# A change to a kernel

A Trainium2 kernel in raw Bass. Each change is traced through the code before it is run; then its result is given, and at the end why.

## The inputs

From the reference program:

~~~python
D_MODEL = 1024
BATCH = 1
SEQ = 1024
DEPTH = 1
HEAD_DIM = 64
A_Q_HEADS = 8
A_KV_HEADS = 2
A_WIDTH = A_Q_HEADS * HEAD_DIM
A_KV_WIDTH = A_KV_HEADS * HEAD_DIM
WINDOW = 128
BLOCK = 128
B_WIDTH = 256
B_BLOCKS = 4
B_BLOCK_DIM = B_WIDTH // B_BLOCKS
CONV_WIDTH = 4
LRU_C = 8.0
C_HEADS = 4
C_WIDTH = C_HEADS * HEAD_DIM
DECAY_RANK = 32
AICL_RANK = 32
VRES_RANK = 16
C_SHIFT_WIDTH = 3 * C_WIDTH + DECAY_RANK + AICL_RANK
GN_EPS = 64e-5
D_MIX = A_WIDTH + B_WIDTH + C_WIDTH
SPLIT_SIZES = (A_WIDTH, A_KV_WIDTH, A_KV_WIDTH, A_WIDTH,
               B_WIDTH, B_WIDTH,
               C_SHIFT_WIDTH, C_WIDTH)
D_IN = sum(SPLIT_SIZES)
LN_EPS = 1e-5
ALPHA = (2 * DEPTH) ** 0.25
BETA = (8 * DEPTH) ** -0.25
_first_inputs = first_inputs
_narrow_inputs = first_inputs
DEPTH_2 = 2
N_A = DEPTH_2 // 2
N_B = DEPTH_2 - N_A
N_META = 16
POOL_WINDOWS = (2, 4, 8, 16)
N_POOL_GROUPS = len(POOL_WINDOWS)
POOL_GROUP_DIM = D_MODEL // N_POOL_GROUPS
N_HEADS = 8
QK_NOPE_DIM = 128
def setup_inputs(seed=0):
    out = dict(first_inputs(seed))
    for name, value in second_inputs(seed + 1).items():
        if name != "x":
            out[name + "_2"] = value
    return out
def setup_inputs(seed=0):
    import zlib
    import numpy as np
    out = dict(_drawn_inputs(seed))
    spreads = {}
    factors = {'attn_sinks': 3.326,
     'meta_tokens_2': 3.48,
     'a_norm_2': 3.158,
     'a_scale_2': 3.119,
     'b_norm_2': 8.0,
     'b_q_norm_2': 8.0,
     'kv_norm_2': 8.0,
     'kv_lat_norm_2': 8.0,
     'router_g_bias_2': 22.047,
     'router_e_bias_2': 6.861}
    for name, (base, spread) in spreads.items():
        noise = np.random.default_rng([zlib.crc32(name.encode()), seed]).standard_normal(out[name].shape)
        drawn = base * np.exp(spread * noise) if base else spread * noise
        out[name] = __import__('jax').numpy.asarray(drawn.astype(out[name].dtype))
    for name, factor in factors.items():
        out[name] = (out[name] * factor).astype(out[name].dtype)
    return out
~~~

## The kernel

This version passes the check below. Parts that the changes do not touch are left out, as marked.

~~~python
from contextlib import ExitStack
import numpy as np
import concourse.bass as bass
from concourse import mybir
F32 = mybir.dt.float32
I32 = mybir.dt.int32
U32 = mybir.dt.uint32
ALU = mybir.AluOpType
ACT = mybir.ActivationFunctionType
AX = mybir.AxisListType
P = 128
D = 1024
KD = D // P
T = 1024
NT = T // P
HD = 64
# ... lines 17 to 20 left out
EXP_HALF = float(np.exp(-0.5))
CH = 64
N_META = 16
L = T + N_META
# ... lines 25 to 52 left out
    def __init__(self, sem, base=0):
        self.sem, self.base, self.n = sem, base, base
    def after(self, count):
        return Signal(self.sem, self.base + count)
    def up(self):
        self.n += 1
        return self.sem, 1
    def at(self, n):
        return self.sem, self.base + n
    def last(self):
        return self.sem, self.n
class Landed:
    def __init__(self, sem):
        self.sem, self.n = sem, 0
# ... lines 67 to 69 left out
    def last(self):
        return self.sem, self.n
class Banks:
    def __init__(self, banks, made, emptied, order):
        self.made, self.emptied = made, emptied
        self.bank, self._full, self._empty, self._before = {}, {}, {}, {}
        counts = {k: s.base for k, s in emptied.items()}
        keys = []
        for q, (key, engine) in enumerate(order):
# ... lines 79 to 85 left out
        self.totals = [made.at(len(keys))] + [(s.sem, counts[k]) for k, s in emptied.items()]
# ... lines 87 to 90 left out
    def free(self, key):
        return self._before[key]
    def fill(self, key):
        up = self.made.up()
        assert (up[0], self.made.n) == self._full[key], key
        return up
    def full(self, key):
        return self._full[key]
    def drain(self, key, engine):
        up = self.emptied[engine].up()
        assert (up[0], self.emptied[engine].n) == self._empty[key], key
        return up
    def empty(self, key):
        return self._empty[key]
# ... lines 105 to 111 left out
def bc_last(ap, n):
    return ap.unsqueeze(2).to_broadcast([ap.shape[0], ap.shape[1], n])
def four(ap):
    return ap.rearrange("p (a b) -> p a b", a=4)
def two(ap, n):
    return ap[:, 0:2 * n].rearrange("p (a b) -> p a b", a=2)
def half_cols(half):
    return slice(512 * half, 512 * half + 512)
def build(nc, io):
    ctx = ExitStack()
    with ctx:
        def signal(name):
            return Signal(ctx.enter_context(nc.semaphore(name)))
        def landed(name):
            return Landed(ctx.enter_context(nc.semaphore("dma_" + name)))
        V, S, G = signal("dve_own"), signal("act_own"), signal("pool_own")
        ARENA = 53200
        arena = ctx.enter_context(nc.sbuf_tensor("arena", [P, ARENA], F32))
        psum = ctx.enter_context(nc.psum_tensor("psum", [P, 8 * 512], F32))
        banks = [psum[:, 512 * i:512 * (i + 1)] for i in range(8)]
        top = [0]
        def take(*dims):
            n = int(np.prod(dims))
            o = top[0]
            top[0] += n + (n % 2)
            assert top[0] <= ARENA, (top[0], dims)
            v = arena[:, o:o + n]
            if len(dims) == 2:
                v = v.rearrange("p (a b) -> p a b", a=dims[0])
            if len(dims) == 3:
                v = v.rearrange("p (a b c) -> p a b c", a=dims[0], b=dims[1])
            return v
        def mm(e, out, lhsT, rhs, start, stop):
            return e.matmul(out, lhsT, rhs, start=start, stop=stop, skip_group_check=True)
        def wait_all(e, points):
            for point in points:
                e.wait_ge(*point)
        xn_dram = nc.dram_tensor("xn_rows", (L, D), F32, kind="Internal").ap()
        y_dram = nc.dram_tensor("expert_rows", (SLOTS, D), F32, kind="Internal").ap()
        ident = take(P)
# ... lines 152 to 154 left out
        eps_ln, eps_gn, eps_rms, eps_kk = take(1), take(1), take(1), take(1)
        ones = take(P)
        pair_ones = take(P)
# ... lines 158 to 172 left out
        def pool_constants(e):
            e.memset(ident, 0.0).then_inc(*G.up())
# ... lines 175 to 178 left out
            keep(e, ident, ident, [[-1, P]], 0, 1, ALU.not_equal, 1.0).then_inc(*G.up())
            same_block(e, pair_ones, HD).then_inc(*constants.up())
            e.memset(zero_rows, 0.0).then_inc(*constants.up())
        m_const, m_zero = constants.at(1), constants.at(2)
        def col(name, i=0, rows=P):
            c = CHAN_AT[name] + i
            return chan[0:rows, c:c + 1]
        h_at = top[0]
        h = take(NS, D)
        top[0] = h_at
        w_bufs = [take(KD, 512) for _ in range(2)]
        top[0] = h_at + NS * D
        xT = take(KD, T)
        yT = take(KD, T)
        base_b1 = top[0]
# ... lines 194 to 197 left out
        LOADS = ["q", "kv", "ga", "rk", "vwa", "lru", "gc"]
        m_w = {name: d_win[i % 2].nth() for i, name in enumerate(LOADS)}
        w_view = {name: w_bufs[i % 2].rearrange("p a b -> p (a b)")[:, 0:KD * WIDTH[name]].rearrange("p (a b) -> p a b", a=KD)
                  for i, name in enumerate(LOADS)}
        top[0] = base_b1
        rkv = take(6, T + 2)
        wa = take(T + 2)
        xb = take(2, T + 4)
# ... lines 206 to 208 left out
        top[0] = base_swa
# ... lines 210 to 222 left out
        proj += [("lru", 256 + P * j, P, half, "gate", 4 + j) for j in range(2) for half in range(2)]
        proj += [("gc", P * j, P, half, "gate", 6 + j) for j in range(2) for half in range(2)]
        gates_in = [n for n, p in enumerate(proj) if p[4] == "gate"]
        first_of = {p[0]: n for n, p in reversed(list(enumerate(proj)))}
        last_of = {p[0]: n for n, p in enumerate(proj)}
        last_half = {p[4:6]: n for n, p in enumerate(proj)}
        pj = Banks(banks[6:], signal("projected"), {"V": signal("projected_out_v"), "S": signal("projected_out_s")},
                   [(n, "V" if p[4] in ("k", "gate") else "S") for n, p in enumerate(proj)])
        sigmoid_in = signal("gate_sigmoid")
        order = []
        for i in range(NT):
            order += [(("x", i, 0), "S"), (("x", i, 1), "V")]
        order += [(("v", g), "S") for g in range(2)]
        for d, n in turns(NT, 4):
            if d == 3:
                order.append((("pv", n), "V"))
            elif d == 2:
                order += [(("tr", n, b), "S" if b % 2 else "V") for b in range(4)]
            elif d == 0:
                order += [(("sc", n, b), "V") for b in range(4)]
        sw = Banks(banks[:6], signal("swa"), {"V": signal("swa_out_v"), "S": signal("swa_out_s")}, order)
        row_max, exps, normed, band_in = signal("swa_max"), signal("swa_exp"), signal("swa_probs"), signal("band")
        band = take(2, P)
        sink_row, sink = take(AH), take(AH)
        d_sink = landed("sinks")
        m_sink = d_sink.nth()
        ORDER = [0, 2, 1, 3, 4, 6, 5, 7]
# ... lines 250 to 255 stand in the diff
        lru_x, lru_s = signal("lru_softplus_in"), signal("lru_softplus_exp")
        def window_cols(n):
            c0 = 0 if n else P
# ... lines 259 to 275 stand in the diff
                return
            e.wait_ge(*pj.full(n))
            ps = pj.bank[n][0:width, :]
            if kind == "gate":
                g = gates_in.index(n)
                if g >= 2:
                    e.wait_ge(*pj.empty(gates_in[g - 2]))
                e.activation(sig[g % 2], ps, ACT.Sigmoid).then_inc(*sigmoid_in.up())
                return
            c = 512 * half
            out, scale = {"q": lambda: (qT[:, j, c:c + 512], HD ** -0.5), "rkv": lambda: (rkv[:, j, 1 + c:513 + c], 1.0),
                          "wa": lambda: (wa[0:64, 1 + c:513 + c], 1.0), "xb": lambda: (xb[:, j, 3 + c:515 + c], 1.0)}[kind]()
            e.activation(out, ps, ACT.Copy, bias=0.0, scale=scale).then_inc(*pj.drain(n, "S"))
        def dve_project(e, n):
            _, _, _, half, kind, j = proj[n]
            ps = pj.bank[n]
            if kind == "k":
                e.wait_ge(*pj.full(n))
                for kv in range(AKV):
                    for dst in range(2):
                        i = e.tensor_copy(kd[64 * dst:64 * dst + 64, kv, half_cols(half)], ps[64 * kv:64 * kv + 64, :])
                        i.then_inc(*(pj.drain(n, "V") if (kv, dst) == (1, 1) else V.up()))
            if kind == "gate":
                g = gates_in.index(n)
                e.wait_ge(*sigmoid_in.at(g + 1))
                e.tensor_tensor(yT[:, j, half_cols(half)], ps, sig[g % 2], ALU.mult).then_inc(*pj.drain(n, "V"))
# ... lines 302 to 327 left out
        def act_first(e):
            for half in range(2):
                for i in range(4 * half, 4 * half + 4):
                    key = ("x", i, 0)
                    e.wait_ge(*sw.full(key))
                    e.activation(xT[:, 0:4, P * i:P * (i + 1)], four(sw.bank[key]), ACT.Copy, bias=0.0).then_inc(*sw.drain(key, "S"))
                if half == 0:
                    e.wait_ge(*lru_x.at(1))
                    e.activation(e_, ab, ACT.Exp, scale=-1.0).then_inc(*lru_s.up())
                for n in range(4 * half, 4 * half + 4):
                    act_project(e, n)
            for g in range(2):
                key = ("v", g)
                e.wait_ge(*sw.full(key))
                e.activation(v_tok[:, 4 * g:4 * g + 4, :], four(sw.bank[key]), ACT.Copy, bias=0.0).then_inc(*sw.drain(key, "S"))
            for n in range(10, N_EARLY):
                act_project(e, n)
        def dve_first(e):
            for i in range(NT):
                key = ("x", i, 1)
                e.wait_ge(*sw.full(key))
                e.tensor_copy(xT[:, 4:8, P * i:P * (i + 1)], four(sw.bank[key])).then_inc(*sw.drain(key, "V"))
# ... lines 350 to 353 left out
        def dve_softplus(e):
# ... lines 355 to 364 left out
            e.reciprocal(s_, s_).then_inc(*V.up())
# ... lines 366 to 391 left out
        def dve_shift(e, kind, j):
# ... lines 393 to 395 left out
            e.wait_ge(*pj.empty(last_half[kind, j]))
# ... lines 397 to 407 left out
        def pe_swa(e):
            for d, n in turns(NT, 4):
# ... lines 410 to 434 left out
                elif d == 0:
                    for f in fills_at(n):
                        pe_project(e, f)
                    if n == 0:
                        e.wait_ge(*pj.empty(7))
                        e.wait_ge(*pj.empty(9))
# ... lines 441 to 455 left out
        def act_swa(e):
            e.wait_ge(*m_fill)
            for d, n in turns(NT, 4):
                if d == 2:
                    for b in (1, 3):
# ... lines 461 to 465 left out
                        e.activation(dst, src, ACT.Copy, bias=0.0).then_inc(*sw.drain(key, "S"))
# ... lines 467 to 469 left out
                elif d == 0:
# ... lines 471 to 475 left out
                    for j in range(AH):
                        e.activation(pm[:, j, c0:], pm[:, j, c0:], ACT.Exp, bias=nm[:, j:j + 1], accum_out=rs[:, j:j + 1]).then_inc(*S.up())
                    e.wait_ge(*row_max.at(2 * n + 2))
                    e.activation(es, es, ACT.Exp).then_inc(*exps.up())
                    if n == NT - 2:
                        e.wait_ge(*shifted.at(5))
                        e.activation(wa[0:32, 1:T + 1], wa[0:32, 1:T + 1], ACT.Tanh).then_inc(*tanh_in.up())
        def dve_swa(e):
            e.wait_ge(*m_fill)
            e.memset(xb[:, :, 0:3], 0.0).then_inc(*V.up())
            e.memset(rkv[:, :, 0:1], 0.0).then_inc(*V.up())
            e.memset(wa[0:64, 0:1], 0.0).then_inc(*V.up())
# ... lines 488 to 492 left out
            for d, n in turns(NT, 4):
                pm, pt, (mx, nm, rs, es, den, rden) = Pm[n % 2], PT[n % 2], st[n % 3]
                c0, _, wd = window_cols(n)
                if d == 3:
                    key = ("pv", n)
                    e.wait_ge(*sw.full(key))
                    if n == 0:
                        e.wait_ge(*pj.empty(N_EARLY - 1))
                    y = yT[:, 0:4, P * n:P * (n + 1)]
                    e.tensor_tensor(y, four(sw.bank[key]), y, ALU.mult).then_inc(*sw.drain(key, "V"))
# ... lines 503 to 509 left out
                        e.tensor_copy(dst, src).then_inc(*sw.drain(key, "V"))
                elif d == 1:
# ... lines 512 to 514 left out
                    e.reciprocal(rden, den).then_inc(*V.up())
                    e.wait_ge(*V.last())
                    e.tensor_tensor(pm[:, :, c0:], pm[:, :, c0:], bc_last(rden, wd), ALU.mult).then_inc(*normed.up())
# ... lines 518 to 542 left out
        def sp_first(e):
# ... lines 544 to 549 left out
            e.wait_ge(*pj.full(last_of["q"]))
# ... lines 551 to 556 left out
            for name, before in (("rk", None), ("vwa", "ga"), ("lru", "rk"), ("gc", "vwa")):
                if before:
                    e.wait_ge(*pj.full(last_of[before]))
                e.dma_start(w_view[name], io["w_in_" + name]).then_inc(d_win[LOADS.index(name) % 2].sem, 16)
        after_swa = sw.totals + [(shifted.sem, 7), (tanh_in.sem, 1), (row_max.sem, 2 * NT), (exps.sem, NT), (normed.sem, NT)]
        top[0] = base_swa + 2 * T
        kk, Lc, av, Ep = (take(2, T) for _ in range(4))
        base_tmp = top[0]
        sgm, Em = take(2, T), take(2, T)
# ... lines 566 to 582 stand in the diff
        mN, id64, mT3, mU3 = take(CH), take(CH), take(3, CH), take(3, CH)
        wa_d, wx_d = take(2, P), take(2, P)
        assert top[0] <= base_xb
        d_w2, d_lru = landed("w2a2"), landed("lru_w")
        m_w2 = d_w2.nth()
# ... lines 588 to 611 stand in the diff
                rows = slice(0, 32) if what == "w" else slice(32, 64)
# ... lines 613 to 618 stand in the diff
                e.wait_ge(*lru_c.at(j + 1))
                for what, wt in (("a", wa_d), ("x", wx_d)):
                    for hf in range(2):
# ... lines 622 to 653 stand in the diff
                    for hf in range(2):
                        key = ("lru", what, j, hf)
                        e.wait_ge(*pr_.full(key))
# ... lines 657 to 715 stand in the diff
                e.tensor_tensor(R[2 + j], R[2 + j], Em[:, j, :], ALU.mult).then_inc(*V.up())
                e.tensor_tensor(R[j], R[j], Ep[:, j, :], ALU.mult).then_inc(*V.up())
# ... lines 718 to 733 stand in the diff
                e.wait_ge(*lru_q.at(j + 1))
                e.activation(q_[:, j, :], q_[:, j, :], ACT.Sqrt).then_inc(*lru_sq.up())
        def dve_lru(e, step):
            if step in (0, 1):
                j = step
                e.wait_ge(*pr_.empty(("lru", "x", 1, 1)))
                e.tensor_tensor(ib[:, j, :], ib[:, j, :], xc[:, j, :], ALU.mult).then_inc(*V.up())
# ... lines 741 to 749 stand in the diff
                e.wait_ge(*lru_sq.at(j + 1))
                e.tensor_tensor(ib[:, j, :], ib[:, j, :], q_[:, j, :], ALU.mult).then_inc(*lru_u.up())
            elif step in (9, 11):
                j = (step - 9) // 2
                e.wait_ge(*lru_u.last())
                e.tensor_tensor_scan(xc[:, j, :], ra[:, j, :], ib[:, j, :], 0.0, ALU.mult, ALU.add).then_inc(*V.up())
            elif step in (13, 16):
                j = (step - 13) // 3
                e.wait_ge(*V.last())
                e.tensor_tensor(yT[:, 4 + j, :], yT[:, 4 + j, :], xc[:, j, :], ALU.mult).then_inc(*lru_v.up())
        def pool_prep(e):
# ... lines 761 to 764 left out
            e.wait_ge(*pr_.full(("wa", 1, "a", 1)))
# ... lines 766 to 798 left out
            for pr in HALVES:
                e.tensor_copy(id64[pr], ident[pr, pr]).then_inc(*masks_in.up())
                e.wait_ge(*masks_in.last())
        def sp_prep(e):
            wait_all(e, after_swa)
            e.dma_start(w2a2[0:64, :], io["w2a2"]).then_inc(d_w2.sem, 16)
            e.wait_ge(*lru_zero.at(2))
            for dst, name in ((wa_d, "lru_wa"), (wx_d, "lru_wx")):
# ... lines 807 to 813 stand in the diff
        areas = [[base_tmp, ARENA], [base_b1 - 2 * KD * T, base_b1 - KD * T]]
        def take_dead(*dims):
            n = int(np.prod(dims))
            for area in areas:
                if area[0] + n <= area[1]:
                    o = area[0]
                    area[0] += n
                    v = arena[:, o:o + n]
# ... lines 822 to 828 stand in the diff
            return dict(tok=take_dead(8, P), N=take_dead(4, CH), T3=take_dead3(3, 4, CH), U3=take_dead3(3, 4, CH), P1=take_dead3(2, 4, CH),
                        P2=take_dead3(2, 4, CH), X1=take_dead3(2, 4, CH), X2=take_dead3(2, 4, CH), Q=take_dead(4, CH), GT=take_dead(2, P),
# ... lines 831 to 836 stand in the diff
                 ("p4a", "S"), ("p4b", "V"), ("x1", "V"), ("p8", "S"), ("x2", "V"), ("akv", "S"), ("x3", "V"), ("xt", "S"), ("q32", "S"),
                 ("pb", "V"), ("q64", "S")]
        BACK = [("x64", "V"), ("gt_0", "S"), ("gt_1", "S"), ("u0", "S")]
# ... lines 840 to 842 left out
        fr = Banks(banks[:4], *pr_.rest(),
                   [((i, n), eng) for i in range(NT) for n, eng in FRONT])
        bk_ = Banks(banks[4:], *pj.rest(),
                    [((i, n), eng) for i in range(NT) for n, eng in BACK])
        states, sq_in, tile_out, y_norm = (signal("rwkv_" + n) for n in ("state", "square", "tile", "norm"))
# ... lines 848 to 858 left out
        def htok(tk, kind, q):
            hh = of_head(q)
            return tk[:, 2 * kind + hh // 2, 64 * (hh % 2):64 * (hh % 2) + 64]
        HALVES = [slice(0, CH), slice(CH, P)]
        def pool_rwkv(e):
            for i in range(NT):
# ... lines 865 to 867 left out
                for j in range(2):
                    e.tensor_scalar(y2[:, j, :], y2[:, j, :], col("gn_w", j), col("gn_b", j), ALU.mult, ALU.add).then_inc(*G.up())
# ... lines 870 to 873 left out
        def pe_rwkv(e):
            wait_all(e, after_prep)
            for i, s in rounds():
# ... lines 877 to 881 left out
                def by_chunk(ring, name, products, *after):
# ... lines 883 to 885 left out
                    for g, (lhs, rhs) in enumerate(products):
                        for q in range(4):
                            for cr in HALVES:
                                o = ring.bank[key][cr, 4 * CH * g + CH * q:4 * CH * g + CH * (q + 1)]
                                m = mm(e, o, lhs(q)[cr], rhs(q)[cr], True, True)
# ... lines 891 to 893 left out
                def tok(kind):
                    return lambda q: htok(tk, kind, q)
                def by_parity(name, products):
# ... lines 897 to 899 left out
                    for g, (lhs, rhs) in enumerate(products):
                        for j in range(2):
                            for u in range(2):
                                for par, pr in enumerate(HALVES):
                                    c = (u + par) % 2
                                    cc = slice(P * i + CH * c, P * i + CH * (c + 1))
                                    o = fr.bank[keys[par]][HALVES[c], 2 * CH * g + CH * j:2 * CH * g + CH * (j + 1)]
# ... lines 907 to 912 stand in the diff
                        key = (i, f"tok{half}")
                        wait_all(e, fr.free(key))
                        for j, src in enumerate(srcs):
                            m = e.transpose(four(fr.bank[key])[:, j, :], src[:, cols], ident)
# ... lines 917 to 955 left out
                elif s in (12, 14):
                    c = (s - 12) // 2
                    ci, cr = 2 * i + c, HALVES[c]
                    e.wait_ge(*(bk_.empty(((ci - 1) // 2, f"dv{(ci - 1) % 2}")) if ci else states.at(1)))
# ... lines 960 to 1022 left out
        def act_rwkv(e):
            wait_all(e, after_prep)
            for i, s in rounds():
# ... lines 1026 to 1028 left out
                def copy(ring, name, dst, src):
                    e.wait_ge(*ring.full((i, name)))
                    e.activation(dst, src, ACT.Copy, bias=0.0).then_inc(*ring.drain((i, name), "S"))
                def heads(ring, name, dst):
                    copy(ring, name, dst, side(ring.bank[i, name], 4))
                if s == 0:
                    if i == 1:
                        e.wait_ge(*lru_u.at(2))
                    for half in range(2):
                        copy(fr, f"tok{half}", tk[:, 4 * half:4 * half + 4, :], four(fr.bank[i, f"tok{half}"]))
# ... lines 1039 to 1058 left out
                elif s == 17:
                    e.wait_ge(*bk_.empty((i, "mean")))
                    e.activation(own["sq"], yb[:, :, cols], ACT.Square).then_inc(*sq_in.up())
                elif s == 18:
                    e.wait_ge(*bk_.full((i, "var")))
# ... lines 1064 to 1072 stand in the diff
                own = sets[i % 2]
                GT, U0, SA, N, X1, X2 = (own[n] for n in ("GT", "u0", "SA", "N", "X1", "X2"))
                cols = slice(P * i, P * (i + 1))
# ... lines 1076 to 1089 left out
                    e.tensor_tensor(dst, src, side(ring.bank[key], n), op).then_inc(*ring.drain(key, "V"))
# ... lines 1091 to 1093 left out
                    e.tensor_copy(dst[:, 1], side(fr.bank[key], 4)).then_inc(*fr.drain(key, "V"))
# ... lines 1095 to 1137 left out
                elif s in (13, 15):
# ... lines 1139 to 1145 left out
                    for j in range(2):
                        e.scalar_tensor_tensor(out=STt[:, ci + 1, j, :], in0=two(bk_.bank[key], HD)[:, j, :], scalar=Ep[:, j, end[0]:end[0] + 1],
# ... lines 1148 to 1150 left out
                    if ci + 2 < NST:
                        STE = sets[(ci + 1) // 2 % 2]["STE"]
                        for j in range(2):
                            e.tensor_scalar(STE[:, j, :], STt[:, ci + 1, j, :], Ep[:, j, end[1]:end[1] + 1], None, ALU.mult).then_inc(*V.up())
# ... lines 1155 to 1162 left out
                elif s == 17:
                    key = (i, "mean")
                    e.wait_ge(*bk_.full(key))
                    e.scalar_tensor_tensor(out=yb[:, :, cols], in0=two(bk_.bank[key], P), scalar=-1.0 / HD, in1=yb[:, :, cols],
                                           op0=ALU.mult, op1=ALU.add).then_inc(*bk_.drain(key, "V"))
                elif s == 19:
                    y2 = yb[:, :, cols]
                    dev = own["dev"]
                    e.wait_ge(*bk_.empty((i, "var")))
                    e.reciprocal(dev, dev).then_inc(*V.up())
                    e.wait_ge(*V.last())
# ... lines 1174 to 1179 stand in the diff
        lng, lnb = take(D), take(D)
        xr = [take(D) for _ in range(2)]
        stats = take(12)
# ... lines 1183 to 1186 left out
        assert top[0] <= base_bands
        top[0] = base_bands
# ... lines 1189 to 1197 left out
        var_in, dev_in, normal, scaled_by, squared, h_zero = (signal("ln_" + n) for n in
                                                             ("var", "dev", "normal", "done", "squares", "zero"))
        bands_in, bands_v = signal("bands"), signal("bands_recip")
        G_TILES = NT - 1
        def pool_out1(e):
# ... lines 1203 to 1206 left out
            for g, w in enumerate(WINDOWS):
# ... lines 1208 to 1222 left out
                e.tensor_tensor(v, v, ident, ALU.subtract).then_inc(*G.up())
# ... lines 1224 to 1230 left out
                e.tensor_tensor(v, v, ident[0:N_META, 0:N_META], ALU.subtract).then_inc(*(bands_in if g == n_g - 1 else G).up())
# ... lines 1232 to 1263 left out
        def dve_out1(e):
            wait_all(e, after_rwkv)
            e.memset(h[:, NT, :], 0.0).then_inc(*h_zero.up())
            for g in range(n_g):
                v = first[0:N_META, g, :]
                e.wait_ge(*bands_in.at(g + 1))
                e.reciprocal(v, v).then_inc(*bands_v.up())
            for i in range(NT):
# ... lines 1272 to 1284 left out
                e.reciprocal(mv[:, 1:2], mv[:, 1:2]).then_inc(*V.up())
# ... lines 1286 to 1294 left out
        def act_out1(e):
# ... lines 1296 to 1302 left out
            for i in range(NT):
                e.wait_ge(*var_in.at(i + 1))
                e.activation(mvs[i][:, 1:2], mvs[i][:, 1:2], ACT.Sqrt, bias=eps_ln).then_inc(*dev_in.up())
# ... lines 1306 to 1308 left out
        after_out1 = o1.totals + [(normal.sem, NT + 1), (scaled_by.sem, G_TILES), (squared.sem, NS), (dev_in.sem, NT),
                                  (bands_in.sem, n_g + 1)]
        top[0] = h_at + NS * D
# ... lines 1312 to 1318 left out
        top[0] = base_b2
# ... lines 1320 to 1330 left out
        top[0] = base_b2
# ... lines 1332 to 1341 left out
        top[0] = base_top = ARENA - KD * NC - NS * ROPE
        wc, rope_cs = take(KD, NC), take(NS, ROPE)
        top[0] = end_wc
# ... lines 1345 to 1365 left out
        def plan_layer(layer):
# ... lines 1367 to 1387 left out
            order = []
# ... lines 1389 to 1437 left out
            order = [(("x", 0, 0), "V"), (("x", 0, 1), "S")]
# ... lines 1439 to 1449 left out
            order = []
# ... lines 1451 to 1525 left out
        def act_pool(e, d, p):
# ... lines 1527 to 1531 left out
            if d == 1:
# ... lines 1533 to 1536 left out
                for j in range(4):
                    e.activation(pooled[p % 3][:, j, 0:n], four(y.rb.bank[key])[:, j, 0:n], ACT.Copy, bias=0.0,
                                 scale=col("a_norm", j)).then_inc(*(y.rb.drain(key, "S") if j == 3 else S.up()))
# ... lines 1540 to 1608 left out
        def act_route(e, y, d, p):
# ... lines 1610 to 1613 left out
            elif d == y.norm_at + 1:
                for hf in range(2):
                    key = ("xt", p, hf)
                    e.wait_ge(*y.rb.full(key))
                    e.activation(y.xgT[:, 4 * hf:4 * hf + 4, P * s:P * (s + 1)], four(y.rb.bank[key]), ACT.Copy,
                                 bias=0.0).then_inc(*y.rb.drain(key, "S"))
            elif d == y.norm_at + 2 and routed(y, p):
# ... lines 1621 to 1623 left out
                e.activation(y.lgT[0:NR, P * s0:P * (s1 + 1)], y.rb.bank[key][0:NR, 0:P * (s1 + 1 - s0)], ACT.Copy,
                             bias=0.0).then_inc(*y.rb.drain(key, "S"))
# ... lines 1626 to 1644 left out
        def dve_table(e, y):
# ... lines 1646 to 1662 left out
            e.tensor_tensor(y.eg, y.lg[:, :, 0:NG], y.m8[:, :, 0:1].to_broadcast([P, ns, NG]), ALU.subtract).then_inc(*y.to_exp.up())
            e.wait_ge(*y.exp.at(1))
            e.tensor_reduce(y.wg, y.eg, AX.X, ALU.add).then_inc(*V.up())
            after()
            e.reciprocal(y.wg, y.wg).then_inc(*V.up())
            e.tensor_copy(y.gi, y.i8[:, :, 0:1].rearrange("p a b -> p (a b)").bitcast(U32)).then_inc(*V.up())
            after()
            e.tensor_tensor(y.pen, bc_mid(y.io4, ns), bc_last(y.gi, NG), ALU.is_equal).then_inc(*V.up())
# ... lines 1671 to 1820 left out
            e.tensor_tensor(hb, bk[:, DE:2 * DE], g, ALU.mult).then_inc(*ring.drain(key, "V"))
# ... lines 1822 to 1873 left out
                e.tensor_copy(y.xt[b % 2][:, 0:4, :], four(y.ex.bank[key])).then_inc(*y.ex.drain(key, "V"))
# ... lines 1875 to 1879 left out
                e.tensor_copy(y.y[b % 3][:, half_cols(0)], y.ex.bank[key]).then_inc(*y.ex.drain(key, "V"))
# ... lines 1881 to 1966 left out
                e.tensor_copy(y.xt[b % 2][:, 0:4, :], four(y.ov.bank[key])).then_inc(*y.ov.drain(key, "V"))
# ... lines 1968 to 1970 left out
                e.tensor_copy(y.y[2][:, half_cols(0)], y.ov.bank[key]).then_inc(*y.ov.drain(key, "V"))
# ... lines 1972 to 2009 left out
        def act_latent_ahead(e, b):
# ... lines 2011 to 2016 left out
            e.activation(wc[:, k, KVL + ROPE:], wc[:, k, KVL + ROPE:], ACT.Copy, bias=0.0,
                         scale=col("b_norm", k)).then_inc(*(wc_scaled if k == KD - 1 else S).up())
# ... lines 2019 to 2046 left out
        order = []
# ... lines 2048 to 2221 left out
                    e.tensor_copy(cqT[:, :, P * s:P * s + n], four(la.bank[key])[:, 0:3, 0:n]).then_inc(*la.drain(key, "V"))
# ... lines 2223 to 2232 left out
        top[0] = base_wc
# ... lines 2234 to 2236 left out
        top[0] = base_mla
        oT = take(MH, T)
        assert top[0] <= ARENA - NT * D
        qn, kn = [take(T) for _ in range(2)], [take(L) for _ in range(2)]
# ... lines 2241 to 2267 left out
        def attend(it):
# ... lines 2269 to 2271 left out
            kc = pos + n
# ... lines 2273 to 2313 left out
        def pe_mla(e):
            wait_all(e, after_latent)
            for item in mla_items():
# ... lines 2317 to 2335 left out
                hh, qi, pos, n, kc, parts = attend(it)
# ... lines 2337 to 2369 left out
        def act_mla(e):
            wait_all(e, after_latent)
            for item in mla_items():
# ... lines 2373 to 2382 left out
                if item[0] == "qk":
# ... lines 2384 to 2388 left out
                    e.activation((qn if what == "q" else kn)[hh % 2][:, c0:c1], sd.bank[item][:, 0:c1 - c0], ACT.Copy,
                                 bias=0.0).then_inc(*sd.drain(item, "S"))
                    continue
                _, d, it = item
                hh, qi, pos, n, kc, parts = attend(it)
# ... lines 2394 to 2413 left out
        def dve_mla(e):
            wait_all(e, after_latent)
            e.wait_ge(*causal_in.at(1))
            for item in mla_items():
# ... lines 2418 to 2420 left out
                hh, qi, pos, n, kc, parts = attend(it)
# ... lines 2422 to 2451 left out
                        e.tensor_copy(ptb[:, j0:j0 + len(ks_), 0:n], four(sd.bank[key])[:, 0:len(ks_), 0:n]).then_inc(*sd.drain(key, "V"))
# ... lines 2453 to 2457 left out
        top[0] = base_b2
# ... lines 2459 to 2480 left out
                e.tensor_tensor(hc, hc, y.rb.bank[key][0:n, :], ALU.add).then_inc(*y.rb.drain(key, "V"))
# ... lines 2482 to 2536 left out
        top[0] = base_b2
# ... lines 2538 to 2691 left out
~~~

## The check

Each version is built for the chip and then run in the instruction-level simulator with its race detector on. The run must end, and the outputs must be finite and agree with the reference within bounds. A version can fail by a data race, a semaphore race, a deadlock, NaN or inf, wrong values, a read of memory that it has not written, or a refusal by the build. The simulator fills memory that was never written with NaN and refuses most reads of bytes that still belong to an earlier tile.

## Change 1, to the kernel above

~~~diff
--- before.py
+++ after.py
@@ -250,6 +250,7 @@
         Pm = [take(AH, 2 * P) for _ in range(2)]
         PT = [take(2 * AH, P) for _ in range(2)]
         st = [[take(AH) for _ in range(6)] for _ in range(3)]
+        base_sums = top[0]
         tmp = [take(T) for _ in range(2)]
         R = [rkv[:, j, 1:T + 1] for j in range(6)]
         shifted, tanh_in = signal("shifted"), signal("tanh")
@@ -259,17 +260,19 @@
             return c0, P * (n - 1) + c0, 2 * P - c0
         def x_ready(half):
             return [sw.empty(("x", 4 * half + 3, 0)), sw.empty(("x", 4 * half + 3, 1))]
-        def pe_project(e, n):
+        def pe_project(e, n, part=range(KD)):
             group, c0, width, half, kind, _ = proj[n]
-            if n == first_of[group]:
-                e.wait_ge(*m_w[group])
-            if kind == "q":
-                wait_all(e, x_ready(half))
-            wait_all(e, pj.free(n))
+            if part[0] == 0:
+                if n == first_of[group]:
+                    e.wait_ge(*m_w[group])
+                if kind == "q":
+                    wait_all(e, x_ready(half))
+                wait_all(e, pj.free(n))
             out = pj.bank[n][0:width, :]
-            for k in range(KD):
+            for k in part:
                 i = mm(e, out, w_view[group][:, k, c0:c0 + width], xT[:, k, half_cols(half)], k == 0, k == KD - 1)
-            i.then_inc(*pj.fill(n))
+            if part[-1] == KD - 1:
+                i.then_inc(*pj.fill(n))
         def act_project(e, n):
             group, c0, width, half, kind, j = proj[n]
             if kind == "k":
@@ -566,17 +569,17 @@
         w2a2 = take(256)
         omka = take(2)
         reset = take(T)
-        end_prep = top[0]
+        kk_dev, kk_r = take(4 * NT), take(4 * NT)
+        kk_b = Em.rearrange("p a b -> p (a b)").rearrange("p (a b) -> p a b", b=HD)
+        assert top[0] <= base_sums
         yb = Lc
-        top[0] = h_at
-        lru_t = take(2, T)
-        assert top[0] >= h_at + KD * 256
         top[0] = h_at + KD * 256
         xc = take(2, T)
         assert top[0] <= h_at + KD * 512
         top[0] = h_at + KD * 512
         ra, ib = take(2, T), take(2, T)
         assert top[0] <= h_at + 2 * KD * 512
+        lru_t = psum[:, 512 * 4:512 * 6]
         base_xb = base_wa + T + 2
         q_ = arena[:, base_xb:base_xb + 2 * T].rearrange("p (a b) -> p a b", a=2)
         top[0] = base_wa
@@ -588,24 +591,27 @@
         m_lru = [d_lru.nth() for _ in range(8)][-1]
         DECAY = [(j, what, hf) for j in range(2) for what in ("w", "a") for hf in range(2)]
         LRU_MM = [(what, j, hf) for j in range(2) for what in ("a", "x") for hf in range(2)]
-        order = [(("kk", j, hf), "S") for j in range(2) for hf in range(2)] + [(("wa",) + x, "S") for x in DECAY]
+        order = [("kn", "S")] + [(("wa",) + x, "S") for x in DECAY] + [(("kk", j, hf), "V") for j in range(2) for hf in range(2)]
         order += [(("lru",) + x, "S") for x in LRU_MM] + [(("rk", j, hf), "V") for j in range(2) for hf in range(2)]
         pr_ = Banks(banks[:6], *sw.rest(), order)
         reset_in, masks_in, lru_zero = signal("reset"), signal("rwkv_masks"), signal("lru_zero")
-        scanned, to_exp, exped, kk_raw, kk_sq, rk_in, prep_v = (signal("prep_" + n) for n in
-                                                               ("scan", "to_exp", "exp", "kk", "kk_sq", "rk", "v_end"))
+        scanned, to_exp, exped, kk_in, kk_sq, rk_in, prep_v = (signal("prep_" + n) for n in
+                                                              ("scan", "to_exp", "exp", "kk", "kk_sq", "rk", "v_end"))
+        conv_in, kk_wide = signal("lru_conv_in"), signal("prep_kk_wide")
         lru_c, lru_a, lru_q, lru_sq, lru_u, lru_v = (signal("lru_" + n) for n in ("conv", "decay", "sqrt_in", "sqrt", "input", "end"))
         left = list(range(N_SWA, len(proj)))
         assert len(left) == 6
+        LATE = left[4:]
+        LATE_AT = {step: (LATE[(step - 1) // 4], range(2 * ((step - 1) % 4), 2 * ((step - 1) % 4) + 2)) for step in range(1, 9)}
         def pe_prep(e):
             pe_project(e, left[0])
             wait_all(e, after_swa)
-            for j in range(2):
-                e.wait_ge(*kk_sq.at(j + 1))
-                for hf in range(2):
-                    key = ("kk", j, hf)
-                    wait_all(e, pr_.free(key))
-                    mm(e, pr_.bank[key], pair_ones, Lc[:, j, half_cols(hf)], True, True).then_inc(*pr_.fill(key))
+            e.wait_ge(*kk_sq.at(2))
+            wait_all(e, pr_.free("kn"))
+            for t in range(NT):
+                for j in range(2):
+                    m = mm(e, pr_.bank["kn"][:, 4 * t + 2 * j:4 * t + 2 * j + 2], Lc[:, j, P * t:P * (t + 1)], pair_ones[:, 0:P:HD], True, True)
+            m.then_inc(*pr_.fill("kn"))
             e.wait_ge(*m_w2)
             for j, what, hf in DECAY:
                 key = ("wa", j, what, hf)
@@ -613,6 +619,15 @@
                 wait_all(e, pr_.free(key))
                 mm(e, pr_.bank[key], w2a2[rows, P * j:P * (j + 1)], wa[rows, 1 + 512 * hf:513 + 512 * hf], True,
                    True).then_inc(*pr_.fill(key))
+            e.wait_ge(*kk_wide.at(2))
+            for j in range(2):
+                for hf in range(2):
+                    key = ("kk", j, hf)
+                    wait_all(e, pr_.free(key))
+                    for u in range(4):
+                        c = 4 * (4 * hf + u) + 2 * j
+                        m = mm(e, four(pr_.bank[key])[:, u, :], kk_b[:, c:c + 2, :].rearrange("p a b -> p (a b)"), ident, True, True)
+                    m.then_inc(*pr_.fill(key))
             for j in range(2):
                 pe_project(e, left[1 + j])
                 e.wait_ge(*m_lru)
@@ -622,32 +637,40 @@
                         key = ("lru", what, j, hf)
                         wait_all(e, pr_.free(key))
                         mm(e, pr_.bank[key], wt[:, j, :], xc[:, j, half_cols(hf)], True, True).then_inc(*pr_.fill(key))
-            pe_project(e, left[3])
-            pe_project(e, left[4])
             for j in range(2):
                 e.wait_ge(*rk_in.at(j + 1))
                 for hf in range(2):
                     key = ("rk", j, hf)
                     wait_all(e, pr_.free(key))
                     mm(e, pr_.bank[key], pair_ones, tmp[j][:, half_cols(hf)], True, True).then_inc(*pr_.fill(key))
-                if j == 0:
-                    pe_project(e, left[5])
+            pe_project(e, left[3])
         def act_prep(e):
             wait_all(e, after_swa)
             for j in range(2):
-                e.wait_ge(*kk_raw.at(j + 1))
-                e.activation(Lc[:, j, :], kk[:, j, :], ACT.Square).then_inc(*kk_sq.up())
+                e.activation(Lc[:, j, :], R[2 + j], ACT.Square, scale=col("k_k", j)).then_inc(*kk_sq.up())
+            e.wait_ge(*pj.full(last_of["vwa"]))
+            for j in range(2):
+                e.wait_ge(*pj.empty(last_half["xb", j]))
+                e.activation(xc[:, j, :], xb[:, j, 0:T], ACT.Identity, bias=col("conv_b", j), scale=col("conv_w", 4 * j)).then_inc(*conv_in.up())
             act_project(e, left[0])
-            for j in range(2):
-                for hf in range(2):
-                    key = ("kk", j, hf)
-                    e.wait_ge(*pr_.full(key))
-                    e.activation(tmp[j][:, half_cols(hf)], pr_.bank[key], ACT.Sqrt, bias=eps_kk).then_inc(*pr_.drain(key, "S"))
+            e.wait_ge(*pr_.full("kn"))
+            e.activation(kk_dev, pr_.bank["kn"][:, 0:4 * NT], ACT.Sqrt, bias=eps_kk).then_inc(*pr_.drain("kn", "S"))
             for j, what, hf in DECAY:
                 key = ("wa", j, what, hf)
                 dst, bias = (sgm, "w0") if what == "w" else (av, "a0")
                 e.wait_ge(*pr_.full(key))
                 e.activation(dst[:, j, half_cols(hf)], pr_.bank[key], ACT.Sigmoid, bias=col(bias, j)).then_inc(*pr_.drain(key, "S"))
+            e.wait_ge(*kk_in.at(1))
+            for c in (0, 2 * NT):
+                e.activation(kk_b[:, c:c + 2 * NT, :], bc_last(kk_r[:, c:c + 2 * NT], HD), ACT.Copy, bias=0.0).then_inc(*kk_wide.up())
+            for j in range(2):
+                e.wait_ge(*scanned.at(j + 1))
+                e.activation(Ep[:, j, :], Lc[:, j, :], ACT.Exp, scale=-EXP_HALF).then_inc(*exped.up())
+                e.wait_ge(*pr_.full(("kk", 1, 1)))
+                e.activation(Em[:, j, :], Lc[:, j, :], ACT.Exp, scale=EXP_HALF).then_inc(*exped.up())
+            for j in range(2):
+                e.wait_ge(*to_exp.at(j + 1))
+                e.activation(sgm[:, j, :], sgm[:, j, :], ACT.Exp, scale=-EXP_HALF).then_inc(*exped.up())
             for j in range(2):
                 act_project(e, left[1 + j])
                 for what, dst, bias in (("a", ra, "lru_ba"), ("x", ib, "lru_bx")):
@@ -657,59 +680,55 @@
                         e.wait_ge(*pj.full(last_of["lru"]))
                         e.activation(dst[:, j, half_cols(hf)], pr_.bank[key], ACT.Sigmoid, bias=col(bias, j)).then_inc(*pr_.drain(key, "S"))
             for j in range(2):
-                e.wait_ge(*scanned.at(j + 1))
-                e.activation(Ep[:, j, :], Lc[:, j, :], ACT.Exp, scale=-EXP_HALF).then_inc(*exped.up())
-                e.activation(Em[:, j, :], Lc[:, j, :], ACT.Exp, scale=EXP_HALF).then_inc(*exped.up())
-            for j in range(2):
-                e.wait_ge(*to_exp.at(j + 1))
-                e.activation(sgm[:, j, :], sgm[:, j, :], ACT.Exp, scale=-EXP_HALF).then_inc(*exped.up())
-            for j in range(2):
                 e.wait_ge(*pr_.empty(("lru", "x", 1, 1)))
                 e.activation(q_[:, j, :], ra[:, j, :], ACT.Tanh, scale=ncl[:, j:j + 1]).then_inc(*S.up())
                 e.activation(ra[:, j, :], ra[:, j, :], ACT.Exp, scale=cl[:, j:j + 1]).then_inc(*lru_a.up())
-            for n in left[3:]:
-                act_project(e, n)
+            act_project(e, left[3])
         def dve_conv(e, j):
-            e.tensor_scalar(xc[:, j, :], xb[:, j, 0:T], col("conv_w", 4 * j), col("conv_b", j), ALU.mult, ALU.add).then_inc(*V.up())
+            e.wait_ge(*conv_in.at(j + 1))
             for t in range(1, 4):
-                e.wait_ge(*V.last())
                 e.scalar_tensor_tensor(out=xc[:, j, :], in0=xb[:, j, t:t + T], scalar=col("conv_w", 4 * j + t), in1=xc[:, j, :],
                                        op0=ALU.mult, op1=ALU.add).then_inc(*(lru_c if t == 3 else V).up())
+                if t < 3:
+                    e.wait_ge(*V.last())
         def dve_prep(e):
             wait_all(e, after_swa)
             k_a = chan[:, CHAN_AT["k_a"]:CHAN_AT["k_a"] + 2]
             e.tensor_scalar(omka, k_a, -1.0, 1.0, ALU.mult, ALU.add).then_inc(*V.up())
             for j in range(2):
-                e.tensor_scalar(kk[:, j, :], R[2 + j], col("k_k", j), None, ALU.mult).then_inc(*kk_raw.up())
-            e.wait_ge(*pj.full(last_of["vwa"]))
-            for j in range(2):
-                e.wait_ge(*pj.empty(last_half["xb", j]))
-                dve_conv(e, j)
-                if j == 0:
-                    dve_project(e, left[0])
+                e.tensor_scalar(kk[:, j, :], R[2 + j], col("k_k", j), None, ALU.mult).then_inc(*V.up())
+            dve_conv(e, 0)
+            dve_project(e, left[0])
+            dve_conv(e, 1)
+            e.wait_ge(*pr_.empty("kn"))
+            e.reciprocal(kk_r, kk_dev).then_inc(*kk_in.up())
             e.wait_ge(*reset_in.at(1))
             for j in range(2):
-                e.wait_ge(*pr_.empty(("kk", j, 1)))
-                e.reciprocal(tmp[j], tmp[j]).then_inc(*V.up())
-                e.wait_ge(*V.last())
-                e.tensor_tensor(kk[:, j, :], kk[:, j, :], tmp[j], ALU.mult).then_inc(*V.up())
                 e.wait_ge(*pr_.empty(("wa", j, "w", 1)))
-                e.wait_ge(*pr_.full(("kk", j, 1)))
                 e.tensor_tensor_scan(Lc[:, j, :], reset, sgm[:, j, :], 0.0, ALU.mult, ALU.add).then_inc(*scanned.up())
-                dve_project(e, left[1 + j])
-                e.wait_ge(*scanned.last())
+            for j in range(2):
+                e.wait_ge(*scanned.at(j + 1))
                 e.tensor_tensor(sgm[:, j, :], Lc[:, j, :], sgm[:, j, :], ALU.subtract).then_inc(*to_exp.up())
             for j in range(2):
+                for hf in range(2):
+                    key = ("kk", j, hf)
+                    kc = kk[:, j, half_cols(hf)]
+                    e.wait_ge(*pr_.full(key))
+                    e.tensor_tensor(kc, pr_.bank[key], kc, ALU.mult).then_inc(*pr_.drain(key, "V"))
+            for j in range(2):
                 e.wait_ge(*pr_.empty(("wa", j, "a", 1)))
-                e.wait_ge(*V.last())
                 e.tensor_scalar(tmp[j], av[:, j, :], col("k_a", j), omka[:, j:j + 1], ALU.mult, ALU.add).then_inc(*V.up())
-                e.tensor_tensor(av[:, j, :], av[:, j, :], kk[:, j, :], ALU.mult).then_inc(*V.up())
                 e.wait_ge(*V.last())
                 e.tensor_tensor(R[2 + j], R[2 + j], tmp[j], ALU.mult).then_inc(*V.up())
                 e.wait_ge(*V.last())
                 e.scalar_tensor_tensor(out=tmp[j], in0=R[j], scalar=col("r_k", j), in1=R[2 + j], op0=ALU.mult,
                                        op1=ALU.mult).then_inc(*rk_in.up())
+                dve_project(e, left[1 + j])
+            e.wait_ge(*pr_.empty(("kk", 1, 1)))
+            for j in range(2):
+                e.tensor_tensor(av[:, j, :], av[:, j, :], kk[:, j, :], ALU.mult).then_inc(*V.up())
             e.wait_ge(*rk_in.last())
+            e.wait_ge(*V.last())
             for j in range(2):
                 e.wait_ge(*exped.at(2 * j + 2))
                 e.tensor_tensor(av[:, j, :], av[:, j, :], Em[:, j, :], ALU.mult).then_inc(*V.up())
@@ -718,16 +737,13 @@
             for j in range(2):
                 e.wait_ge(*exped.at(5 + j))
                 e.tensor_tensor(kk[:, j, :], kk[:, j, :], sgm[:, j, :], ALU.mult).then_inc(*prep_v.up())
-            for n in left[3:5]:
-                dve_project(e, n)
             for j in range(2):
                 for hf in range(2):
                     key = ("rk", j, hf)
                     e.wait_ge(*pr_.full(key))
                     e.tensor_tensor(bonus[:, j, half_cols(hf)], pr_.bank[key], R[4 + j][:, half_cols(hf)],
                                     ALU.mult).then_inc(*pr_.drain(key, "V"))
-                if j == 0:
-                    dve_project(e, left[5])
+            dve_project(e, left[3])
         def act_lru(e, step):
             if step in (5, 6):
                 j = step - 5
@@ -741,9 +757,11 @@
             elif step in (2, 3):
                 j = step - 2
                 e.wait_ge(*lru_a.at(j + 1))
-                e.tensor_tensor(lru_t[:, j, :], ra[:, j, :], ra[:, j, :], ALU.mult).then_inc(*V.up())
+                if j:
+                    e.wait_ge(*lru_q.at(1))
+                e.tensor_tensor(lru_t, ra[:, j, :], ra[:, j, :], ALU.mult).then_inc(*V.up())
                 e.wait_ge(*V.last())
-                e.scalar_tensor_tensor(out=q_[:, j, :], in0=lru_t[:, j, :], scalar=1.0, in1=q_[:, j, :], op0=ALU.add,
+                e.scalar_tensor_tensor(out=q_[:, j, :], in0=lru_t, scalar=1.0, in1=q_[:, j, :], op0=ALU.add,
                                        op1=ALU.mult).then_inc(*lru_q.up())
             elif step in (7, 8):
                 j = step - 7
@@ -807,7 +825,7 @@
                 for b in range(4):
                     pr = slice(64 * (b % 2), 64 * (b % 2) + 64)
                     e.dma_start(dst[pr, b // 2, 64 * (b % 2):64 * (b % 2) + 64], io[name][b]).then_inc(d_lru.sem, 16)
-        after_prep = pr_.totals + pj.totals + [(prep_v.sem, 2), (exped.sem, 6), (lru_a.sem, 2), (rk_in.sem, 2), m_lru]
+        after_prep = pr_.totals + [pj.empty(left[3])] + [(prep_v.sem, 2), (exped.sem, 6), (lru_a.sem, 2), (rk_in.sem, 2), m_lru]
         Bf = [av[:, j, :] for j in range(2)]
         Af = [kk[:, j, :] for j in range(2)]
         Kf, Rf, Vf = [R[2], R[3]], [R[0], R[1]], [R[4], R[5]]
@@ -822,7 +840,6 @@
                     return v.rearrange("p (a b) -> p a b", a=dims[0]) if len(dims) == 2 else v
             raise AssertionError(dims)
         NST = 2 * NT + 1
-        STt = take_dead(NST, P).rearrange("p c (a v) -> p c a v", a=2)
         def take_dead3(a, b, c):
             return take_dead(a, b * c).rearrange("p a (b c) -> p a b c", b=b)
         def tile_set():
@@ -831,6 +848,8 @@
                         akv=take_dead(4, HD), u0=take_dead(4, HD), SA=take_dead(4, HD), ys=take_dead(2, P), STE=take_dead(2, HD),
                         sq=take_dead(2, P), dev=take_dead(2, P))
         sets = [tile_set()]
+        assert areas[1][0] == base_b1 - 2 * KD * T
+        STt = take_dead(NST, P).rearrange("p c (a v) -> p c a v", a=2)
         areas.append([base_xb, base_swa])
         sets.append(tile_set())
         FRONT = [("ab0", "V"), ("ab1", "V"), ("tok0", "S"), ("tok1", "S"), ("p2a", "S"), ("p2b", "V"), ("kr0", "V"), ("kr1", "V"),
@@ -907,6 +926,10 @@
                                     m = mm(e, o, lhs[j][pr, cc], rhs[j][pr, cc], True, True)
                                     if (g, j, u) == (len(products) - 1, 1, 1):
                                         m.then_inc(*fr.fill(keys[par]))
+                if i == 0 and s in LATE_AT:
+                    pe_project(e, *LATE_AT[s])
+                if (i, s) == (0, 10):
+                    wait_all(e, pj.totals)
                 if s == 0:
                     by_parity("ab", [(Af, Bf), (Bf, Af)])
                     for half, srcs in enumerate(((Bf[0], Bf[1], Kf[0], Kf[1]), (Af[0], Af[1], Vf[0], Vf[1]))):
@@ -1064,9 +1087,11 @@
                     e.activation(own["dev"], two(bk_.bank[i, "var"], P), ACT.Sqrt, bias=eps_gn, scale=1.0 / HD).then_inc(*bk_.drain((i, "var"), "S"))
                 if i == 0:
                     act_lru(e, s)
+                if (i, s) == (0, 9):
+                    for n in LATE:
+                        act_project(e, n)
         def dve_rwkv(e):
             wait_all(e, after_prep)
-            e.memset(STt[:, 0], 0.0).then_inc(*states.up())
             e.memset(sets[0]["STE"], 0.0).then_inc(*V.up())
             e.wait_ge(*masks_in.at(2))
             for i, s in rounds():
@@ -1174,6 +1199,10 @@
                     e.tensor_tensor(y2, y2, dev, ALU.mult).then_inc(*y_norm.up())
                 if i == 0:
                     dve_lru(e, s)
+                if (i, s) == (0, 9):
+                    for n in LATE:
+                        dve_project(e, n)
+                    e.memset(STt[:, 0], 0.0).then_inc(*states.up())
         after_rwkv = fr.totals + bk_.totals + [(tile_out.sem, NT), (lru_v.sem, 2), (states.sem, 1), (sq_in.sem, NT), (lru_sq.sem, 2)]
         top[0] = base_b1
         wo1 = take(KD, D)
~~~

### Trace

1. Hunks in order.
- `base_sums` marks the arena just before `tmp`.
- `pe_project` gains `part`.
- Prep gains `kk_dev`, `kk_r`, with `kk_b` over `Em`. `lru_t` moves from `h_at` to PSUM banks 4 and 5.
- The `pr_` order becomes kn, 8 wa, 4 kk, 8 lru, 4 rk. New signals: `kk_in`, `kk_wide`, `conv_in`. `LATE = left[4:]`.
- `pe_prep`, `act_prep`, `dve_conv` and `dve_prep` are reordered. ACT does the squares and the first conv tap.
- `after_prep` uses `pj.empty(left[3])`. `STt` is allocated after `sets[0]`.
- The rwkv loops take the LATE projections at tile 0: PE steps 1-8, ACT and DVE step 9. The PE waits `pj.totals` at step 10, and the `STt` memset moves to step 9.

2. Space. Prep ends at base_swa + 2048 (skip) + 8192 + 4096 + 256 + 2 + 1024 + 64 = base_swa + 15682 words. From base_swa the visible takes are band 256, sinks 16, Pm 4096, PT 4096, st 144, or 8608. `qT`, `kd`, `v_tok` (4096 + 2048 + 1024 by their indexing) would give 15776 if they stand there, 94 words (376 bytes) above. Their takes are left out, so the total cannot be formed fully, but nothing printed breaks `assert top[0] <= base_sums`.

3. Does `sets[0]` stay out of xT? One set is 1024+256+768+768+2048+256+256+256+256+256+256+128+256+256 = 7040 words. With base_sums + 2048 <= 53200 and step 2's assert, base_swa <= 35470, so base_tmp = base_swa + 10240 <= 45710 and area 0 holds at least 7490. The set fits, and `assert areas[1][0] == ...` holds.

4. Split projection. LATE_AT gives left[4] parts (0,1), (2,3), (4,5), (6,7) at steps 1-4 and left[5] at 5-8. `start` is k == 0 and `stop` is k == 7, once each, and the fill increments only when `part[-1] == 7`. Between parts the PE writes `fr` banks 0-3, while `pj` is on 6 and 7. The Trainium skill's PSUM page says that a first matmul clears bits only in its own bank, so the partial sums survive.

5. Weights and xT during the LATE projections. `gc` is LOADS index 6, so it lies in w_bufs[0], width 256: h_at to h_at + 2048. The old `lru_t` stood there and is gone; `xc` begins at h_at + KD*256. `STt` may lie in xT, but its memset follows `dve_project` for left[5], which waits `sigmoid_in`, which follows `pj.full(left[5])`; all xT reads are over.

6. `lru_t` in banks 4 and 5. Earlier users are `pr_` keys, drained through `pr_.totals` in `after_prep`. For j = 1, `lru_q.at(1)` holds the overwrite until the first read is done. The product has two SBUF inputs and an fp32 PSUM output; the next op has one PSUM input and `q_` in SBUF: both legal. Can a `bk_` fill of bank 4 meet it? The PE waits `pj.totals` at (0,10), incremented by DVE at (0,9), after DVE waited `lru_sq.at(2)` at step 8, itself after `lru_q`. The step that first fills a `bk_` key is left out.

7. `kn`. Output columns 4t+2j, t = 0..7, end at 31; lhsT is Lc [128 channels, 128 tokens], rhs columns 0 and 64 of pair_ones. Each is token by two head sums. All 32 columns are written before `fill("kn")`, which rides on the last matmul. ACT writes `kk_dev` from exactly 32 columns, and DVE waits `pr_.empty("kn")` before `kk_r`.

8. `kk` broadcast. For j=0, hf=0, u=0, c = 0; for j=1, hf=1, u=3, c = 4*7+2 = 30, so c+2 = 32 is in range. lhsT [token, 128] against `ident` yields [channel, token] with the factor of head m//64. This matches the old normalisation. `kk_wide.at(2)` covers both copies; ACT waits `pr_.full(("kk",1,1))` before writing Em over `kk_b`, and the preceding Ep write touches other bytes.

9. Bank rotation of `pr_`, six banks: kn 0; wa 1-5,0,1,2; kk 3,4,5,0; lru 1,2,3,4,5,0,1,2; rk 3,4,5,0. PE fills in this order, and each engine drains in its own order: ACT kn, wa, lru; DVE kk, rk. The asserts in `fill` and `drain` agree.

10. Removed waits. Lc overwritten by the scan formerly waited on kk full; now `pr_.empty("kn")` comes earlier on DVE and implies both the squares and their reads. R[2+j] is rewritten after the same wait, so ACT's square read is closed. Raw `kk` is read by the PSUM multiply after `dve_conv` waited `V.last()`, which counts its increments. `av*kk` comes after `pr_.empty(("kk",1,1))`, and av's read into tmp was waited by `V.last()`.

11. Conv. ACT waits vwa full (xc lies over those weights) and its own `xb` drains; the zero columns from DVE are behind `after_swa`. DVE waits `conv_in.at(j+1)`; taps 1, 2, 3 each wait for the one before, and tap 3 raises `lru_c`. The PE waits `lru_c`. Tanh into `q_`, over xb, follows the drained lru products, which follow `lru_c`.

12. Deadlock? PE left[1] follows the kk products, which need `kk_wide`, then `kk_in`, then DVE conv(1): no dependence on left[1]. ACT waits `to_exp`, issued by DVE before any left[1] wait. DVE's left[2] needs ACT after lru j=0, whose banks 1-4 are freed by ACT's wa and DVE's earlier kk drains. PE left[3] needs left[1] emptied, which DVE does before rk_in(2). `exped` keeps order Ep0, Em0, Ep1, Em1, sgm0, sgm1, as `at(2*j+2)` and `at(5+j)` expect.

13. rwkv cycle? PE (0,10) needs DVE (0,9), which needs ACT (0,9) and the PE fill at step 8; none needs a later PE step. `states.at(1)` is awaited at PE step 12, after DVE step 9. `pj` drains on V are left[4], left[5] before any `bk_` V drain, provided `bk_` starts at step 10 or later; steps 12-17 printed agree.

14. `sig` is now written in rwkv. Its double use is guarded by `pj.empty(gates_in[g - 2])`. Its address, and `rounds()`, are left out, so whether a set covers `sig`, or tile 1 begins before (0,9), cannot be read. ACT's (1,0) `lru_u.at(2)` wait still closes `q_`.

15. Weighing: no printed line shows a fault. The riskiest new access is the xT area shared by the LATE projections and `STt`, closed by placing the memset after `dve_project` for LATE; next is `lru_t` in banks 4 and 5, held by `wait_all(e, pj.totals)`. The remaining doubt is the unseen `sig` placement and round lag. The forecast is a pass.

Verdict before the run: it passes the check (chance of passing: 77 in 100).

### Result

The version passed the check. It also gave the right result on a Trainium2 chip.

## Why change 1 passed

A near version failed with a data race:

~~~text
RaceCondition: Single-core race (core 0)
WRITE(psum) without proper synchronization with prior op READ(psum) which is DVE instruction #241, but this WRITE is only synchronized with DVE instructions through #240.
Prior Instruction I-10388 : DVE TensorScalarPtr wait:S[dve_own]>=103 out=[dt.float32@arena_set+33270:[[53200, 128], [1, 1024]]] in=[dt.float32@psum_set+2048:[[4096, 128], [1, 1024]], 1, dt.float32@arena_set+33270:[[53200, 128], [1, 1024]]] op0=AluOpType.add reverse0=False op1=AluOpType.mult reverse1=False apply_transpose=False is_tensor_scalar_addr=False is_scalar_tensor_tensor=True is_tensor_tensor_scan=False negate_second_output=False  update:S[lru_sqrt_in]++1
[cut]
~~~

From that version to this one:

~~~diff
--- before.py
+++ after.py
@@ -758,4 +758,6 @@
                 j = step - 2
                 e.wait_ge(*lru_a.at(j + 1))
+                if j:
+                    e.wait_ge(*lru_q.at(1))
                 e.tensor_tensor(lru_t, ra[:, j, :], ra[:, j, :], ALU.mult).then_inc(*V.up())
                 e.wait_ge(*V.last())
~~~

The easy place to break is `lru_t`. It was `take(2, T)` with a half for each j; now `lru_t = psum[:, 512 * 4:512 * 6]` is one 1024-column area used for both. At j = 0 the `scalar_tensor_tensor` reads it and raises `lru_q`. At j = 1 the `tensor_tensor` into `lru_t` overwrites it. Waits on `V` do not cover that reader here: its increment is on `lru_q`, and the last `V` increment before the overwrite is that of the j = 0 `tensor_tensor`, issued before it. The passing version has `if j:` and `e.wait_ge(*lru_q.at(1))` before the overwrite.

The near version lacks only those two lines. Its message names the prior READ: `psum_set+2048` with 1024 columns, which is 4*512, the start of bank 4, and `S[lru_sqrt_in]++1`, the increment of `lru_q`. The WRITE is synchronised with DVE only through #240, while the read is #241. The writer is cut off, so it is likely the j = 1 product.

The deciding rule comes from the message: a DVE overwrite needs a wait or an explicit drain covering the earlier read, even with the prior reader on DVE. The Trainium skill's VectorE page says that the DRAIN does not make a same-engine read-after-write safe; it does not state this write-after-read case. This version gave the right result on the chip. The near version on a chip is not run.

The trace in hindsight. The forecast was right. Step 6 decided it: "`lru_q.at(1)` holds the overwrite until the first read is done" is the line that the near version lacks. Step 15 ranked the `STt` area first and named only the `pj.totals` wait for banks 4 and 5; that wait orders the later `bk_` fills, while the near fault was closed by the wait in step 6. Step 2 rested on left-out takes and step 14 on the unseen `sig` address and `rounds()`; step 13 was conditional on when `bk_` starts. The pass shows that the build accepted the space and that no race or deadlock was reported there; it does not reveal the hidden lines.

To carry over. When a scratch buffer with one half per iteration becomes a single shared area, find the last reader of the first use and the semaphore it increments, and check that the next overwrite comes behind a wait that covers that read, on that semaphore or on a later increment that proves it, or behind an explicit drain, even on the same engine.
